# A change to a kernel

A Trainium2 kernel in Tile for eight cores. Each change is traced through the code before it is run; then its result is given, and at the end why.

## The inputs

From the reference program:

~~~python
D_MODEL = 1024
BATCH = 1
SEQ = 256
DEPTH = 2
DEC_BATCH = 1
DEC_SEQ = 1024
PAST_LEN = 256
GRID_W = 64
D_HYENA = 256
D_SCONV = 256
N_HEADS = 8
QK_NOPE = 64
QK_ROPE = 32
QK_DIM = QK_NOPE + QK_ROPE
V_DIM = 64
D_MLA = N_HEADS * V_DIM
D_MIX = D_HYENA + D_SCONV + D_MLA
Q_LORA = 256
KV_LORA = 128
ROPE_THETA = 10000.0
HY_EMB = 33
HY_BANDS = (HY_EMB - 1) // 2
HY_FF = 64
HY_FAST_DECAY = 0.3
HY_SLOW_DECAY = 1.5
HY_TARGET = 1e-2
HY_SHIFT = 0.05
D_FF = ((8 * D_MODEL) // 3 + 255) // 256 * 256
N_IN = 3 * D_HYENA + 3 * D_SCONV + Q_LORA + KV_LORA + QK_ROPE
EPS = 1e-6
Q_BLOCK = 128
kernel_name = 'hybrid_hyena_sconv_mla_diffusion_step'
~~~

The reference program's inputs, by name, type and shape, before any split over the cores:

~~~text
x_prompt: bfloat16 [1, 256, 1024]
x_sample: bfloat16 [1, 1024, 1024]
cache_ckv: bfloat16 [1, 2, 256, 128]
cache_kpe: bfloat16 [1, 2, 256, 32]
c: bfloat16 [1, 1024]
c_ctx: bfloat16 [1024]
w_mod: bfloat16 [2, 1024, 6144]
b_mod: bfloat16 [2, 6144]
g_norm1: bfloat16 [2, 1024]
w_in: bfloat16 [2, 1024, 1952]
hy_conv: bfloat16 [2, 3, 768]
hy_w1: bfloat16 [2, 33, 64]
hy_b1: bfloat16 [2, 64]
hy_freq: bfloat16 [2, 64]
hy_w2: bfloat16 [2, 64, 64]
hy_b2: bfloat16 [2, 64]
hy_w3: bfloat16 [2, 64, 512]
hy_bias: bfloat16 [2, 256]
sc_conv: bfloat16 [2, 3, 256]
g_q: bfloat16 [2, 256]
w_uq: bfloat16 [2, 256, 768]
g_kv: bfloat16 [2, 128]
w_ukv: bfloat16 [2, 128, 1024]
g_qh: bfloat16 [2, 96]
g_kh: bfloat16 [2, 96]
g_grp: bfloat16 [2, 1024]
w_out: bfloat16 [2, 1024, 1024]
g_norm2: bfloat16 [2, 1024]
w_ff_gate: bfloat16 [2, 1024, 2816]
w_ff_up: bfloat16 [2, 1024, 2816]
w_ff_down: bfloat16 [2, 2816, 1024]
~~~

## The kernel

This version passes the check below. Parts that the changes do not touch are left out, as marked.

~~~python
import math
import numpy as np
import ml_dtypes
import concourse.bass as bass
from concourse import mybir
F32 = mybir.dt.float32
BF = mybir.dt.bfloat16
HF = mybir.dt.float16
AF = mybir.ActivationFunctionType
ALU = mybir.AluOpType
AX = mybir.AxisListType
RG = [list(range(8))]
EPS = 1e-6
T = 160
# ... lines 15 to 42 left out
def rot_tabs(L):
    def tab(f):
# ... lines 45 to 47 left out
        st = np.concatenate([np.repeat(s[:, None], 32, 1), np.repeat(-c[:, None], 32, 1)], 1)
# ... lines 49 to 53 left out
def rope_tabs():
    L = 1024
# ... lines 56 to 61 left out
    st = np.stack([-s, s], 2).reshape(L, 32)
    return ct.astype(np.float32), st.astype(np.float32)
def kernel(tc, ins, outs):
    nc = tc.nc
    V, S, G, PE, SY = nc.vector, nc.scalar, nc.gpsimd, nc.tensor, nc.sync
# ... lines 67 to 94 left out
    with ExitStack() as es:
        cp = es.enter_context(tc.sbuf_pool(name="consts", bufs=1))
# ... lines 97 to 99 left out
        fp = fes.enter_context(tc.sbuf_pool(name="filt", bufs=1))
# ... lines 101 to 109 left out
        def bc(ap, shape):
            return ap.broadcast_to(shape)
# ... lines 112 to 115 left out
        def after(ins, other):
            tc.add_manual_dep(ins.ins, other.ins.name, mybir.DependencyInfo(mybir.DependencyClass.Sync, mybir.DependencyReason.DATA), reason="pacing")
# ... lines 118 to 126 left out
        SY.dma_start(out=crow[0:8, :], in_=ins["c"][0, :].rearrange("(a b) -> a b", b=128))
        SY.dma_start(out=crow[8:16, :], in_=ins["c_ctx"][:].rearrange("(a b) -> a b", b=128))
        ident = cp.tile([128, 128], BF, name="ident")
        G.dma_start(out=ident[:], in_=d_id[:, :])
        vrow = cp.tile([50, 128], BF, name="vrow")
        vrow2 = cp.tile([64, 128], BF, name="vrow2")
        def rows(ap):
            return ap.rearrange("l (a b) -> (l a) b", b=128)
        def load_wm(l, mid=None):
            ws = []
            for hh in range(2):
                w = fp.tile([128, 8, 384], BF, tag="wmod", name="wmod", bufs=2)
                bulk(w[:], ins["w_mod"][l][:, hh * 384:(hh + 1) * 384].rearrange("(k p) n -> p k n", p=128))
                ws.append(w)
                if mid is not None and hh == 0:
                    mid()
            return ws
        xin = fp.tile([128, 1024], BF, name="xin")
        xinp = fp.tile([32, 1024], BF, name="xinp")
        FL = {}
        def filter_loads_a():
            pr = FL["pr"] = fp.tile([128, 3], BF, name="prb")
            for i, nme in enumerate(("hy_b1", "hy_b2", "hy_freq")):
                S.dma_start(out=pr[:, i:i + 1], in_=ins[nme][:, :].rearrange("l (k o) -> (l k) o", o=1))
            w2b = FL["w2b"] = fp.tile([128, 64], BF, name="w2b")
            S.dma_start(out=w2b[:], in_=ins["hy_w2"][:, :, :].rearrange("l k c -> (l k) c"))
            zt = FL["zt"] = fp.tile([66, 1280], HF, name="zt")
            S.dma_start(out=zt[:], in_=d_z[:, :])
            w1 = FL["w1"] = fp.tile([66, 128], BF, name="w1b")
            for i in range(2):
                S.dma_start(out=w1[33 * i:33 * i + 33].rearrange("p (l c) -> p l c", l=2), in_=ins["hy_w1"][:, :, :].rearrange("l k c -> k l c"))
        def filter_loads_w():
            w3b = FL["w3b"] = fp.tile([128, 2, 32], BF, name="w3b")
            SY.dma_start(out=w3b[:], in_=ins["hy_w3"][:, :, :].rearrange("l k (h c) -> (l k) h c", h=2)[:, :, bass.ds(pid_sp * 32, 32)])
            win = FL["win"] = fp.tile([128, 10, 2, 32], F32, name="winw")
            SY.dma_start(out=win[:].rearrange("p k i c -> p (k i c)"), in_=d_win[bass.ds(pid_sp, 1)].rearrange("o p c -> (o p) c"))
            bia = FL["bia"] = fp.tile([128, 2, 32], BF, name="hbias")
            for l in range(2):
                SY.dma_start(out=bia[:, l], in_=ins["hy_bias"][l, :].partition_broadcast(128))
        def filter_loads_b():
            for i in range(2):
                SY.dma_start(out=csp[:, i], in_=d_csp[i].rearrange("(k p) f -> p k f", p=128))
                SY.dma_start(out=csrp[:, i, 0], in_=d_csrp[i])
        def later_loads():
            FL["rot"] = fp.tile([128, 5, 2, 128], F32, name="rot")
            for i in range(2):
                for a in range(0, 8, 4):
                    bulk(cs[:, i, a:a + 4], d_cs[i, a * 128:(a + 4) * 128].rearrange("(k p) f -> p k f", p=128), gate=GATE[0])
            bulk(FL["rot"][:], d_rot[:, :, :, :].rearrange("(k p) i b c -> p k i (b c)", p=128))
            for i in range(2):
                bulk(csr[:, i], d_csr[i].rearrange("(k p) f -> p k f", p=128))
        cs = cp.tile([128, 2, 8, 512], HF, name="cs")
        csp = cp.tile([128, 2, 2, 128], HF, name="csp")
        csr = cp.tile([128, 2, 4, 512], HF, name="csr")
        csrp = cp.tile([128, 2, 1, 128], HF, name="csrp")
        sgn = cp.tile([128, 1], F32, name="sgn")
        def load_win(l):
            wl = wi.tile([128, 8, 416], BF, tag="winl", name="winl", bufs=1)
            w = wi.tile([128, 8, 1536], BF, tag="win", name="win", bufs=1)
            src = ins["w_in"][l].rearrange("(k p) n -> p k n", p=128)
            def D(o, i):
                SY.dma_start(out=o, in_=i)
# ... lines 189 to 195 left out
        G.dma_start(out=vrow[32:44, :], in_=rows(ins["b_mod"][:, :]))
        G.dma_start(out=vrow[0:16, :], in_=rows(ins["g_norm1"][:, :]))
        G.dma_start(out=vrow[16:32, :], in_=rows(ins["g_norm2"][:, :]))
        G.dma_start(out=vrow[44:48, :], in_=rows(ins["g_q"][:, :]))
        G.dma_start(out=vrow[48:50, :], in_=ins["g_kv"][:, :])
        def load_x():
            SY.dma_start(out=xin[:], in_=ins["x_sample"][0])
            SY.dma_start(out=xinp[:], in_=ins["x_prompt"][0])
        WM0 = load_wm(0, load_x)
        SY.dma_start(out=sgn[:], in_=d_sgn[:, :])
        wl0 = wi.tile([128, 8, 416], BF, tag="winl", name="winl", bufs=1)
        w0 = wi.tile([128, 8, 1536], BF, tag="win", name="win", bufs=1)
# ... lines 208 to 213 stand in the diff
            SY.dma_start(out=uq[:], in_=ins["w_uq"][l].rearrange("(k p) n -> p k n", p=128))
            uqs.append(uq)
            w = cp.tile([128, 128], BF, name=f"ukv{l}")
            SY.dma_start(out=w[:], in_=ins["w_ukv"][l])
            wukv.append(w)
        gb = fp.tile([128, 2, 2, 96], BF, name="gqb")
        for l in range(2):
            SY.dma_start(out=gb[:, l, 0], in_=ins["g_qh"][l, :].partition_broadcast(128))
            SY.dma_start(out=gb[:, l, 1], in_=ins["g_kh"][l, :].partition_broadcast(128))
        mskt = cp.tile([128, 1], F32, name="mskt")
        SY.dma_start(out=mskt[:], in_=d_msk[bass.ds(pid_sp, 1)].rearrange("o p c -> (o p) c"))
        WIN0 = (wl0, w0)
# ... lines 226 to 229 left out
        csl = cp.tile([16, 128], HF, name="csl")
        S.activation(csl[:], crow[:], AF.Silu)
        ident16 = cp.tile([128, 128], HF, name="ident16")
        V.tensor_copy(ident16[:], ident[:])
        ors = cp.tile([128, 2], F32, name="ors")
        G.memset(ors[:], 1.0)
        orr = cp.tile([128, 2], F32, name="orr")
        ones = {}
        for n in (1024, 512, 256, 128):
            ones[n] = cp.tile([128, 128], BF, name=f"ones{n}")
            G.memset(ones[n][:], 1.0 / n)
        epst = {}
        for n in (1, 96, 128, 512):
            epst[n] = cp.tile([128, 1], F32, name=f"eps{n}")
            G.memset(epst[n][:], EPS * n)
        def table_log_exp():
            tc.keep_in_program_order(S.preload_act_table_set("natural_log_exp_and_others"))
# ... lines 247 to 250 left out
        G.memset(lat[:, 480:640], 0.0)
        gath = pp.tile([128, 10, LAT], HF, name="gath")
        G.memset(gath[:, 0, 672:704], 0.0)
        G.memset(gath[:, 9, 672:704], 0.0)
        zsend = pp.tile([128, 8, 64], HF, name="zsend")
        zrecv = pp.tile([128, 8, 64], HF, name="zrecv")
        ysend = pp.tile([128, 8, 64], HF, name="ysend")
        yrecv = pp.tile([128, 8, 64], HF, name="yrecv")
# ... lines 259 to 263 left out
        cT = cp.tile([128, 8, 2], HF, name="cT")
        vec = cp.tile([128, 114], F32, name="vec")
# ... lines 266 to 276 left out
        gat = cp.tile([128, 16], F32, name="gat")
        modp = cp.tile([128, 2, 12], F32, name="modp")
        modg = cp.tile([128, 2, 8, 12], F32, name="modg")
        mods, Ab = [None, None], [None, None]
        MODP = {}
        def mod_own(l, wm):
# ... lines 283 to 287 left out
            MODP[l] = V.tensor_tensor(out=modp[:, l, :].rearrange("p (m g) -> p m g", g=2), in0=pm[:, 0:12].rearrange("p (m g) -> p m g", g=2),
                            in1=bc(vec[:, 102 + 6 * l:108 + 6 * l].unsqueeze(2), [128, 6, 2]), op=ALU.add)
        def mod_gather(l):
            with tc.collective(replica_groups=RG, shared_outs=[modg[:, l]], sems=1) as cc:
                (rv,) = cc.sems
                inc = cc.remote_dma_broadcast_einops(modg[:, l], modp[:, l], remote_sem=rv, repeat="R p f -> S p R f")
                cc.wait_inc(rv, inc, acquire=[modg[:, l]])
# ... lines 295 to 297 left out
        def mod_put(l):
            md = cp.tile([128, 6, 8, 2], F32, name=f"mod{l}")
            GATE["mod", l] = V.tensor_copy(md[:].rearrange("p a b g -> p (a b g)"), modg[:, l].rearrange("p r f -> p (r f)"))
            ab = cp.tile([128, 2, 8, 2], F32, name=f"ab{l}")
            for i, (si, gi) in enumerate(((1, 0), (4, 16))):
                V.scalar_tensor_tensor(out=ab[:, i], in0=md[:, si], scalar=1.0,
                                       in1=bc(vec[:, gi + 8 * l:gi + 8 * l + 8].unsqueeze(2), [128, 8, 2]), op0=ALU.add, op1=ALU.mult)
            mods[l], Ab[l] = md, ab
        x = pp.tile([128, 8, T], F32, name="x")
        def squares_new():
            return wk.tile([128, 8, T], BF, tag="sq", name="sq", bufs=1)
        sq = squares_new()
        def norm_ms(sq):
# ... lines 311 to 313 left out
            rstd = wk.tile([128, T], F32, tag="rstd", name="rstd", bufs=2)
            rstd_of(rstd[:], ms[:, 0:T])
            return rstd
        def warm(n):
            p = P()
            for _ in range(n):
                PE.matmul(p[:, 0:128], ones[1024][:], ones[1024][:], start=True, stop=True)
        kfs = []
        def filt_mlp():
            w2f = fp.tile([128, 128], BF, name="w2f")
            prf = fp.tile([128, 3], F32, name="prf")
            G.memset(w2f[:], 0.0)
            V.tensor_copy(prf[:], FL["pr"][:])
            V.tensor_scalar(prf[:, 2:3], prf[:, 2:3], 1.0 / (2 * math.pi), None, ALU.mult)
            FL["w2f"], FL["prf"], FL["h"] = w2f, prf, FL["zt"]
            yield
            V.tensor_copy(w2f[0:64, 0:64], FL["w2b"][0:64])
            V.tensor_copy(w2f[64:128, 64:128], FL["w2b"][64:128])
            yield
        def filt_stage(st):
            MAGIC = 12582912.0
            prf, cur = FL["prf"], FL["h"]
            lw = FL["w2f"] if st else FL["w1"]
            u = fp.tile([128, 1280], F32, tag="fu", name="fu")
            n1 = fp.tile([128, 1280], F32, tag="fn", name="fn")
            hn = fp.tile([128, 1280], HF, tag="fh", name="fh", bufs=2)
            FL["h"] = hn
            ch = ((0, 512), (512, 1024), (1024, 1280))
# ... lines 342 to 348 stand in the diff
            for a, b in ch:
                V.tensor_tensor(out=u[:, a:b], in0=u[:, a:b], in1=n1[:, a:b], op=ALU.subtract)
            yield
            for a, b in ch:
                S.activation(hn[:, a:b], u[:, a:b], AF.Sin, scale=2 * math.pi * (1.0 - 1e-6))
        def filt_taps(l):
            hw = fp.tile([128, 10, 2, 32], F32, tag="hw", name="hw")
            q = slice(64 * l, 64 * l + 64)
            for a, n in ((0, 8), (8, 2)):
                p = P()
                for k in range(n):
# ... lines 360 to 368 stand in the diff
            ki = cp.tile([128, 5, 2, 2, 32], HF, name=f"ki{l}")
            for a, nj, f0, nf, mat in ((0, 8, 0, 4, cs), (8, 2, 4, 1, csp)):
                tmps = []
                for i in range(2):
                    p = P()
                    for f in range(nf):
                        for k in range(nj):
                            PE.matmul(p[:, f * 128:(f + 1) * 128], mat[:, i, k, f * 128:(f + 1) * 128], pm2[:, a + k].rearrange("p b c -> p (b c)"), start=(k == 0), stop=(k == nj - 1))
                        yield
                    t_ = fp.tile([128, 512], F32, tag="kt", name="kt", bufs=2)[:].rearrange("p (f c) -> p f c", f=4)
                    V.tensor_tensor(out=t_[:, 0:nf], in0=p[:, 0:nf * 128].rearrange("p (f c) -> p f c", c=128), in1=FL["rot"][:, f0:f0 + nf, i], op=ALU.mult)
                    tmps.append(t_)
                kk = fp.tile([128, 4, 2, 2, 32], F32, tag="kk", name="kk")
                V.tensor_tensor(out=kk[:, 0:nf].rearrange("p f b h c -> p f (b h c)"), in0=tmps[0][:, 0:nf], in1=tmps[1][:, 0:nf], op=ALU.add)
                for b in range(2):
                    V.scalar_tensor_tensor(out=kr[:, f0:f0 + nf, b], in0=bc(FL["bia"][:, l].unsqueeze(1), [128, nf, 32]), scalar=1.0 / (nf * 256), in1=kk[:, 0:nf, b, 0], op0=ALU.mult, op1=ALU.add)
                    for i in range(2):
                        G.tensor_scalar(ki[:, f0:f0 + nf, i, b], kk[:, 0:nf, b, 1], 1.0 if i != b else -1.0, None, ALU.mult)
            kfs.append((kr, ki))
        cr = cond_rows()
        next(cr)
        fm = filt_mlp()
        next(fm)
        st0 = filt_stage(0)
        next(st0)
        next(st0)
        next(cr)
        for _ in st0:
            pass
        warm(16)
        next(fm)
# ... lines 400 to 402 left out
            PE.transpose(pxp[:, k * 32:(k + 1) * 32], xinp[:, k * 128:(k + 1) * 128], ident[0:32, 0:32])
        V.tensor_copy(x[:, :, 0:128], pxs[:].rearrange("p (k t) -> p k t", k=8))
        V.tensor_copy(x[:, :, 128:160], pxp[:, 0:256].rearrange("p (k t) -> p k t", k=8))
        for q in range(2):
            S.activation(sq[:, 4 * q:4 * q + 4], x[:, 4 * q:4 * q + 4], AF.Square)
        for _ in mod_own(0, WM0):
            pass
        mod_put0 = mod_gather(0)
# ... lines 411 to 426 stand in the diff
        sx_ms = norm_ms(sq)
        warm(40)
        def norm_h(rstd, a, b, early=None):
            h = wk.tile([128, 8, T], HF, tag="h", name="h", bufs=1)
            xn = wk.tile([128, 8, T], HF, tag="xn", name="xn", bufs=1)
# ... lines 432 to 452 stand in the diff
            for t_ in range(8):
                g = gath[:, 1 + t_]
                o = (t_ % 4) * 96
                PE.matmul(kb[t_ // 4][:, o:o + 64], g[:, 320:448], wukv[l][:, 0:64], start=True, stop=True)
                PE.matmul(kb[t_ // 4][:, o + 64:o + 96], g[0:32, 480:608], ident[0:32, 0:32], start=True, stop=True)
            for t_ in range(8):
                g = gath[:, 1 + t_]
                for k in range(2):
# ... lines 461 to 465 left out
            AK = wk.tile([128, 768], F32, tag="mix", name="AK")[:].rearrange("p (t c) -> p t c", t=8)
            jk = wk.tile([128, 3, T], BF, tag="sql", name="jk")[:].rearrange("p a b -> p (a b)")[:, 0:384].rearrange("p (t c) -> p t c", t=4)
            rk = wk.tile([128, 8], F32, tag="qr1", name="rk")
            rq = wk.tile([128, 8], F32, tag="qr0", name="rq")
            for b in range(2):
                S.activation(AK[:, 4 * b:4 * b + 4], kv[b], AF.Square)
                V.tensor_reduce(rk[:, 4 * b:4 * b + 4], AK[:, 4 * b:4 * b + 4], AX.X, ALU.add)
            rstd_of(rk[:], rk[:], 96)
            return kv, qv, vb, AK, jk, rk, rq
        def project_in(l, rstd, WIN):
            wl, W = WIN
            if l == 0:
                h = norm_h(rstd, None, None, early=mod_put0)
            else:
                h = norm_h(rstd, Ab[l][:, 0], mods[l][:, 0])
# ... lines 481 to 490 left out
            if l == 0:
                next(st1)
            sql = wk.tile([128, 3, T], BF, tag="sql", name="sql")
            S.activation(sql[:].rearrange("p a b -> p (a b)"), pl[:, 0:480], AF.Square)
            msl = P()
            for i in range(2):
                PE.matmul(msl[:, 0:T], ones[256][:], sql[:, i], start=(i == 0), stop=(i == 1))
            PE.matmul(msl[:, T:2 * T], ones[128][:], sql[:, 2], start=True, stop=True)
            S.copy(lat[0:32, 480:640], pk[0:32, 0:T])
# ... lines 500 to 509 stand in the diff
                                       in1=rl[:, 0 if i < 2 else 1], op0=ALU.mult, op1=ALU.mult)
            with tc.collective(replica_groups=RG, shared_outs=[gath[:]], sems=1) as cc:
                (rv,) = cc.sems
                inc = cc.remote_dma_broadcast_einops(gath[:, 1:9, :], lat[:], remote_sem=rv, repeat="R p f -> S p R f")
# ... lines 514 to 534 stand in the diff
                    V.tensor_copy(bh[:, :, 0:2], gl[:, :, 1:4:2])
                    V.tensor_copy(bh[:, :, 2:4], gr_[:, :, 0:4:2])
                    banks = front_mm(l)
                p = P()
                for i in range(3):
                    t_ = 3 * g3 + i
                    for k in range(8):
                        PE.matmul(p[:, i * T:(i + 1) * T], W[:, k, t_ * 128:(t_ + 1) * 128], h[:, k, :], start=(k == 0), stop=(k == 7))
                pvw = p[:, 0:480].rearrange("p (a t) -> p a t", a=3)
                def evac(g3=g3, pvw=pvw):
                    S.copy(ub[:, 3 * g3:3 * g3 + 3, 1:129], pvw[:, :, 0:128])
                    V.tensor_copy(ub[:, 3 * g3:3 * g3 + 3, 131:163], pvw[:, :, 128:160])
                if g3 < 3:
# ... lines 548 to 559 left out
            return ub, edges, (*banks, evac)
        G.memset(zsend[:], 0.0)
        G.memset(ysend[:], 0.0)
        G.memset(osend[:], 0.0)
        G.memset(KT[96:128, :], 0.0)
        G.memset(KT[96:97, :], 1.0)
        G.memset(QT[96:128, :], 0.0)
        G.memset(VA[:, :, 64:65], 1.0)
        gqk, M1, M2 = [], [], []
        def gains():
            for l in range(2):
                gf = cp.tile([128, 2, 96], F32, name=f"gqk{l}")
# ... lines 572 to 575 left out
                gqk.append(gf)
            V.tensor_scalar(gkv[:], vec[:, 100:102], 128 ** 0.5, None, ALU.mult)
        def rope_tables():
            for l in range(2):
                gf = gqk[l]
                m1 = cp.tile([128, 2, 8, 32], F32, name=f"m1_{l}")
                m2 = cp.tile([128, 2, 8, 32], F32, name=f"m2_{l}")
                for j in (1, 0):
                    G.tensor_tensor(out=m1[:, j], in0=rope[:, :, 0], in1=bc(gf[:, j, 64:96].unsqueeze(1), [128, 8, 32]), op=ALU.mult)
                    for h in range(2):
                        for a in range(2):
                            o = a * 16 + h * 8
                            oo = a * 16 + (1 - h) * 8
                            G.tensor_tensor(out=m2[:, j, :, o:o + 8], in0=rope[:, :, 1, o:o + 8],
                                            in1=bc(gf[:, j, 64 + oo:72 + oo].unsqueeze(1), [128, 8, 8]), op=ALU.mult)
                M1.append(m1)
                M2.append(m2)
# ... lines 593 to 599 stand in the diff
            rstd_of(rsc[:], rsc[:], 128)
            cn = fp.tile([128, 4, 128], HF, name="cn")
            V.tensor_tensor(out=cn[:], in0=ck[:], in1=bc(rsc[:].unsqueeze(2), [128, 4, 128]), op=ALU.mult)
            yield
            ptc = PH()
            for t_ in range(4):
                PE.transpose(ptc[:, t_ * 128:(t_ + 1) * 128], cn[:, t_], ident16[:])
            for l in range(2):
                S.activation(cxT[:, 2 * l:2 * l + 2], ptc[:, l * 256:(l + 1) * 256].rearrange("p (t c) -> p t c", t=2), AF.Copy, scale=gkv[:, l:l + 1])
            yield
        def plain_norm(src, n, l, js, name):
            a = wk.tile([128, 768], F32, tag="mix", name="pna")[:, 0:384].rearrange("p (t c) -> p t c", t=4)
            r = wk.tile([128, 4], F32, tag="pnr", name="pnr")
            o = wk.tile([128, 8, T], HF, tag="ymix", name="pno")[:].rearrange("p a b -> p (a b)")[:, 0:384].rearrange("p (t c) -> p t c", t=4)
            S.activation(a[:, 0:n], src, AF.Square)
            V.tensor_reduce(r[:, 0:n], a[:, 0:n], AX.X, ALU.add)
            rstd_of(r[:, 0:n], r[:, 0:n], 96)
            V.tensor_tensor(out=a[:, 0:n], in0=src, in1=bc(r[:, 0:n].unsqueeze(2), [128, n, 96]), op=ALU.mult)
            for i, j in enumerate(js):
                V.tensor_tensor(out=o[:, 2 * i:2 * i + 2], in0=a[:, 2 * i:2 * i + 2], in1=bc(gqk[l][:, j].unsqueeze(1), [128, 2, 96]), op=ALU.mult)
            return o
        def context_keys(l):
            pm = P()
            for i in range(2):
                PE.matmul(pm[:, i * 96:i * 96 + 64], cxT[:, 2 * l + i], wukv[l][:, 0:64], start=True, stop=True)
                PE.matmul(pm[:, i * 96 + 64:i * 96 + 96], ident[:], ckp[:, 2 * l + i], start=True, stop=True)
# ... lines 626 to 634 left out
        pm2s = []
        UB0, EDGE0, BANK0 = project_in(0, sx_ms, WIN0)
        pm2_0 = pm2s[0]
        rope_tables()
        hand0.__exit__(None, None, None)
        def conv(dst, src, base, tile_i, stride, E=None):
# ... lines 641 to 645 left out
            E.scalar_tensor_tensor(out=dst, in0=src[:, 1:163], scalar=wv(1), in1=dst, op0=ALU.mult, op1=ALU.add)
            E.scalar_tensor_tensor(out=dst, in0=src[:, 2:164], scalar=wv(2), in1=dst, op0=ALU.mult, op1=ALU.add)
        def front(l, open_wa, banks, ub, edges):
            puts = [edges(0)]
            kv, qv, vb, AK, jk, rk, rq, evac = banks
            AQ = wk.tile([128, 2, T], F32, tag="rl", name="AQ")[:].rearrange("p a b -> p (a b)")[:, 0:256].rearrange("p (t c) -> p t c", t=8)
            OK = wk.tile([128, 8, T], HF, tag="ymix", name="OK")[:].rearrange("p a b -> p (a b)")[:, 0:768].rearrange("p (t c) -> p t c", t=8)
            OQ = wk.tile([128, 8, T], HF, tag="xn", name="OQ", bufs=1)[:].rearrange("p a b -> p (a b)")[:, 0:768].rearrange("p (t c) -> p t c", t=8)
# ... lines 654 to 658 left out
            for b in range(2):
                V.tensor_tensor(out=AK[:, 4 * b:4 * b + 4], in0=kv[b], in1=bc(rk[:, 4 * b:4 * b + 4].unsqueeze(2), [128, 4, 96]), op=ALU.mult)
# ... lines 661 to 663 left out
            def rope(j, a, o):
# ... lines 665 to 669 left out
                G.tensor_tensor(out=t1, in0=a, in1=M1[l][:, j], op=ALU.mult)
# ... lines 671 to 675 left out
                if j:
                    V.tensor_tensor(out=o[:, :, 0:64], in0=AK[:, :, 0:64], in1=bc(gqk[l][:, 1, 0:64].unsqueeze(1), [128, 8, 64]), op=ALU.mult)
                V.tensor_tensor(out=o[:, :, 64:96], in0=t1, in1=t2, op=ALU.add)
# ... lines 679 to 708 left out
            wa = open_wa()
            zp4 = wa.tile([128, 2, 128], HF, tag="zp4", name="zp4")
            glp = wa.tile([128, 5, 256], HF, tag="glp", name="glp")
# ... lines 712 to 714 left out
            def hyena_in():
# ... lines 716 to 725 left out
                with tc.collective(replica_groups=RG, shared_outs=[zrecv[:]], sems=1) as cc:
                    (rv,) = cc.sems
                    inc = cc.remote_dma_broadcast_einops(zrecv[:], zsend[:], remote_sem=rv, rearrange="R p S f -> S p R f")
                    cc.wait_inc(rv, inc, acquire=[zrecv[:]])
                yield
            return wa, cv, hyena_in, glp
        def prompt_qkv(l, wa, glp):
            pm = P()
            for i in range(2):
                c = slice(i * 128, (i + 1) * 128)
                PE.matmul(pm[:, i * 96:i * 96 + 64], glp[:, 2, c], wukv[l][:, 0:64], start=True, stop=True)
                PE.matmul(pm[:, i * 96 + 64:i * 96 + 96], glp[0:32, 3, c], ident[0:32, 0:32], start=True, stop=True)
                for k in range(2):
                    PE.matmul(pm[:, 192 + i * 96:288 + i * 96], glp[:, k, c], uqs[l][:, k, :], start=(k == 0), stop=(k == 1))
                PE.matmul(pm[:, 384 + i * 64:448 + i * 64], glp[:, 2, c], wukv[l][:, 64:128], start=True, stop=True)
            o = wk.tile([128, 8, T], HF, tag="ymix", name="pno")[:].rearrange("p a b -> p (a b)")[:, 0:384].rearrange("p (t c) -> p t c", t=4)
            a = wk.tile([128, 768], F32, tag="mix", name="pna")[:, 0:384].rearrange("p (t c) -> p t c", t=4)
            r = wk.tile([128, 4], F32, tag="pnr", name="pnr")
            src = pm[:, 0:384].rearrange("p (t c) -> p t c", t=4)
            for i in range(4):
                S.activation(a[:, i], src[:, i], AF.Square, accum_out=r[:, i:i + 1])
            S.copy(VA[:, 8:10, 0:64], pm[:, 384:512].rearrange("p (t c) -> p t c", t=2))
            rstd_of(r[:], r[:], 96)
            for i in range(4):
                S.activation(a[:, i], src[:, i], AF.Copy, scale=r[:, i:i + 1])
            for i, j in enumerate((1, 0)):
                G.tensor_tensor(out=o[:, 2 * i:2 * i + 2], in0=a[:, 2 * i:2 * i + 2], in1=bc(gqk[l][:, j].unsqueeze(1), [128, 2, 96]), op=ALU.mult)
            yield
            pt = PH()
            for i in range(4):
                PE.transpose(pt[0:96, i * 128:(i + 1) * 128], o[:, i, :], ident16[:])
            S.copy(KT[0:96, 1024:1280], pt[0:96, 0:256])
            S.copy(QT[0:96, 1024:1280], pt[0:96, 256:512])
# ... lines 759 to 782 left out
        def attend(half, wa):
            q0 = 512 * half
            if half < 2:
                ks = list(range(8)) + [10, 11]
                o = ACC()
                pend = []
                def pv():
                    ki, t_, pt_ = pend.pop(0)
                    for i in range(4):
                        PE.matmul(o[:, i * 65:(i + 1) * 65], pt_[:, i * 128:(i + 1) * 128], VA[:, t_, :], start=(ki == 0 and i == 0), stop=(ki == len(ks) - 1 and i == 3), skip_group_check=True)
                for ki, t_ in enumerate(ks):
                    p = P()
                    PE.matmul(p[:, 0:512], KT[:, t_ * 128:(t_ + 1) * 128], QT[:, q0:q0 + 512], start=True, stop=True)
                    pt_ = wa.tile([128, 512], HF, tag="pt", name="pt", bufs=4)
                    S.activation(pt_[:], p[:, 0:512], AF.Exp)
                    pend.append((ki, t_, pt_))
                    if len(pend) > 3:
                        pv()
                    yield
                while pend:
                    pv()
                yield
                ov = o[:, 0:260].rearrange("p (s c) -> p s c", s=4)
                rec = wa.tile([128, 4, 1], F32, tag="rec", name="rec", bufs=2)
                V.reciprocal(rec[:], ov[:, :, 64:65])
                V.tensor_tensor(out=osend[:, 4 * half:4 * half + 4, 0:64], in0=ov[:, :, 0:64], in1=bc(rec[:], [128, 4, 64]), op=ALU.mult)
                return
            pts = []
            for t_ in (8, 9):
                p = P()
                PE.matmul(p[:, 0:256], KT[:, t_ * 128:(t_ + 1) * 128], QT[:, q0:q0 + 256], start=True, stop=True)
                pt_ = wa.tile([128, 256], HF, tag="pt2", name="pt2", bufs=2)
                S.activation(pt_[:, 0:256], p[:, 0:256], AF.Exp)
                pts.append((pt_, t_))
                yield
            for hh in range(2):
                o = ACC()
                for i in range(4):
                    s_ = 4 * hh + i
                    for ki, (pt_, t_) in enumerate(pts):
                        PE.matmul(o[0:32, i * 65:(i + 1) * 65], pt_[:, s_ * 32:(s_ + 1) * 32], VA[:, t_, :], start=(ki == 0), stop=(ki == 1))
                ov = o[0:32, 0:260].rearrange("p (s c) -> p s c", s=4)
                rec = wa.tile([128, 4, 1], F32, tag="rec", name="rec", bufs=2)
                V.reciprocal(rec[0:32], ov[:, :, 64:65])
                V.tensor_tensor(out=osend[0:32, 4 * hh:4 * hh + 4, 64:128], in0=ov[:, :, 0:64], in1=bc(rec[0:32], [32, 4, 64]), op=ALU.mult)
        def long_conv_in(l, wa, banks):
            zx = wa.tile([128, 1024], HF, tag="zx", name="zx")[:].rearrange("p (r a c) -> p r a c", r=8, a=2)
            S.copy(zx[:, :, :, 0:32], zrecv[:].rearrange("p r (a c) -> p r a c", a=2))
            S.activation(zx[:, :, :, 32:64], zrecv[:].rearrange("p r (a c) -> p r a c", a=2), AF.Copy, scale=sgn[:])
            yield
            for pr_i, (n, mat) in enumerate(((4, cs), (1, csp))):
                p = banks[pr_i] = (ACC if pr_i == 0 else P)()
                for f in range(n):
                    for i in range(2):
                        for k in range(8):
                            lt = mat[:, i, k if n == 4 else k // 4, f * 128:(f + 1) * 128]
                            PE.matmul(p[:, (2 * f + i) * 64:(2 * f + i + 1) * 64], lt, zx[:, k, pr_i], start=(k == 0), stop=(k == 7))
                    yield
# ... lines 841 to 854 left out
        def long_conv_out(l, wa, Ys):
            for pr_i, (n, mat) in enumerate(((4, cs), (1, csp))):
# ... lines 857 to 873 left out
                yb = wa.tile([128, 8, 32], F32, tag="yb", name="yb")
                S.activation(yb[0:m], pvw[:, :, 1], AF.Copy, scale=sgn[0:m, :])
                V.tensor_tensor(out=ysend[0:m, :, oc:oc + 32], in0=pvw[:, :, 0], in1=yb[0:m], op=ALU.add)
                yield
        def pool_conv(dst, src, base, stride, tmp):
            for tap in range(3):
                c = base + tap * stride
                w = bc(vec[:, c:c + 2].unsqueeze(2), [128, 2, 162])
                G.tensor_tensor(out=tmp if tap else dst, in0=src[:, :, tap:tap + 162], in1=w, op=ALU.mult)
                if tap:
                    G.tensor_tensor(out=dst, in0=dst, in1=tmp, op=ALU.add)
        def short_conv(l, ub, cv, res):
# ... lines 886 to 888 left out
            G.tensor_tensor(out=pc_[:], in0=ub[:, 8:10], in1=ub[:, 10:12], op=ALU.mult)
# ... lines 890 to 892 left out
            mix = wk.tile([128, 768], F32, tag="mix", name="mix")[:, 0:4 * T].rearrange("p (a t) -> p a t", a=4)
            for c0, c1, uo in ((0, 128, 0), (128, 160, 130)):
                G.tensor_tensor(out=mix[:, 2:4, c0:c1], in0=sc[:, :, uo:uo + c1 - c0], in1=ub[:, 6:8, uo + 1:uo + 1 + c1 - c0], op=ALU.mult)
            ymix = wk.tile([128, 8, T], HF, tag="ymix", name="ymix")
            sqm = wk.tile([128, 4, T], BF, tag="sqm", name="sqm")
            rgs = {}
            def grp_norm_a(j):
                V.tensor_tensor(out=sqm[:, 2 * j:2 * j + 2], in0=mix[:, 2 * j:2 * j + 2], in1=mix[:, 2 * j:2 * j + 2], op=ALU.mult)
# ... lines 901 to 903 left out
                rg = rgs[j] = wk.tile([128, T], F32, tag="rstd", name="rg", bufs=2)
                rstd_of(rg[:], msg[:, 0:T])
            def grp_norm_b(j):
                rg = rgs[j]
                for i in range(2):
                    c = 32 + 8 * l + 2 * j + i
                    V.scalar_tensor_tensor(out=ymix[:, 2 * j + i], in0=mix[:, 2 * j + i], scalar=vec[:, c:c + 1], in1=rg[:], op0=ALU.mult, op1=ALU.mult)
            res.extend([ymix, mix, grp_norm_a, grp_norm_b])
# ... lines 912 to 922 left out
        for l in range(2):
            md, ab = mods[l], Ab[l]
            if l == 0:
                ub, edges, banks = UB0, EDGE0, BANK0
            else:
                wi_es = ExitStack()
                wi = wi_es.enter_context(tc.sbuf_pool(name="winp1", bufs=1, side="right", reuse_waits="tile"))
                WIN = load_win(1)
                with tc.manual_schedule(engines={ET.PE, ET.DVE, ET.Activation}):
                    ub, edges, banks = project_in(1, norm_ms(sq), WIN)
# ... lines 933 to 941 left out
            wa, cv, hyena_in, glp = front(l, open_wa, banks, ub, edges)
            hand.__exit__(None, None, None)
            hand = tc.manual_schedule(engines={ET.PE, ET.DVE, ET.Activation, ET.Pool})
            hand.__enter__()
            hy = hyena_in()
            if l == 0:
                d0, mo = filt_dft(0, pm2_0), mod_own(1, WM1)
                fa = {n: [d0] for n in range(12)}
                for n in range(6, 12):
                    fa[n].append(mo)
            else:
# ... lines 953 to 968 stand in the diff
                fb[1].extend([d0, d0])
            if l == 0:
                for _ in mo:
                    pass
            put1 = scores_max(1, wa, fb)
# ... lines 974 to 1002 stand in the diff
            next(at2)
            next(at2)
            py = PH()
            yc = wa.tile([128, 2, 256], HF, tag="yc", name="yc")
            V.tensor_copy(yc[:, 0].rearrange("p (r c) -> p r c", r=8), yrecv[:, :, 0:32])
            V.tensor_copy(yc[0:32, 1].rearrange("p (r c) -> p r c", r=8), yrecv[0:32, :, 32:64])
            for j in range(2):
                PE.transpose(py[:, j * T:j * T + 128], yc[:, 0, j * 128:(j + 1) * 128], ident16[:])
                PE.transpose(py[:, j * T + 128:(j + 1) * T], yc[0:32, 1, j * 128:(j + 1) * 128], ident16[0:32, 0:32])
            pyv = py[:, 0:2 * T].rearrange("p (j t) -> p j t", j=2)
            V.tensor_tensor(out=mix[:, 0:2, 0:128], in0=pyv[:, :, 0:128], in1=cv[:, 0:2, 0:128], op=ALU.mult)
            V.tensor_tensor(out=mix[:, 0:2, 128:160], in0=pyv[:, :, 128:160], in1=cv[:, 0:2, 130:162], op=ALU.mult)
            for _ in at1:
                pass
            for _ in at2:
                pass
            with tc.collective(replica_groups=RG, shared_outs=[orecv[:]], sems=1) as cc:
                (rv,) = cc.sems
                inc = cc.remote_dma_broadcast_einops(orecv[:], osend[:], remote_sem=rv, rearrange="R p S f -> S p R f")
                cc.wait_inc(rv, inc, acquire=[orecv[:]])
            on = wa.tile([128, 1024], HF, tag="zx", name="on")[:].rearrange("p (i c) -> p i c", i=2)
            def own_attn_norm():
                osq = wa.tile([128, 512], F32, tag="hyA", name="osq", bufs=1)[:, 0:512].rearrange("p (r c) -> p r c", r=8)
                osp = wa.tile([128, 512], F32, tag="hyB", name="osp", bufs=1)[0:32, 0:512].rearrange("p (r c) -> p r c", r=8)
# ... lines 1027 to 1031 left out
            grp_norm_a(0)
            grp_norm_b(0)
            if l == 0:
                for _ in range(5):
                    next(d1)
            own_attn_norm()
            if l == 0:
                for _ in d1:
                    pass
                fes.close()
                wf = es.enter_context(tc.sbuf_pool(name="ffw", bufs=1, reuse_waits="tile"))
            wo = wf.tile([128, 8, 1024], BF, tag="wo", name="wo", bufs=1)
            for i in range(2):
                bulk(wo[:, 4 * i:4 * i + 4], ins["w_out"][l][512 * i:512 * i + 512].rearrange("(k p) n -> p k n", p=128), gate=GATE[l])
            GU, WD = [], []
            for g in range(11):
                c = slice(g * 256, (g + 1) * 256)
                w = wf.tile([128, 8, 2, 256], BF, tag="gu", name="gu", bufs=4)
                D = bulk if g < 4 else (lambda o, i: SY.dma_start(out=o, in_=i))
                D(w[:, :, 0], ins["w_ff_gate"][l][:, c].rearrange("(k p) n -> p k n", p=128))
                D(w[:, :, 1], ins["w_ff_up"][l][:, c].rearrange("(k p) n -> p k n", p=128))
                GU.append(w)
                w = wf.tile([128, 2, 1024], BF, tag="wd", name="wd", bufs=4)
                D(w[:], ins["w_ff_down"][l][c, :].rearrange("(k p) n -> p k n", p=128))
                WD.append(w)
# ... lines 1057 to 1059 left out
            for k in (2, 3, 0, 1):
                for m in range(8):
                    PE.matmul(acc_of(m), wo[:, k, m * 128:(m + 1) * 128], ymix[:, k], start=(k == 2 and m < 3), stop=False, skip_group_check=True)
# ... lines 1063 to 1066 left out
            for j in range(4):
                c = 8 * l + 4 + j
                if j % 2:
                    V.tensor_scalar(ymix[:, 4 + j], po[:, j * T:(j + 1) * T], gat[:, c:c + 1], None, ALU.mult)
                else:
                    S.activation(ymix[:, 4 + j], po[:, j * T:(j + 1) * T], AF.Copy, scale=gat[:, c:c + 1])
            hand.__exit__(None, None, None)
            sq = squares_new()
            for m in range(8):
                for k in (4, 5, 6, 7):
                    PE.matmul(acc_of(m), wo[:, k, m * 128:(m + 1) * 128], ymix[:, k], start=False, stop=(k == 7), skip_group_check=True)
                for c0, c1, g in GR:
                    V.scalar_tensor_tensor(out=x[:, m, c0:c1], in0=acc_of(m)[:, c0:c1], scalar=md[:, 2, m, g:g + 1], in1=x[:, m, c0:c1], op0=ALU.mult, op1=ALU.add)
# ... lines 1080 to 1122 left out
                fin = wk.tile([128, 8, T], BF, tag="xn", name="fin", bufs=1)
# ... lines 1124 to 1139 left out
        with tc.collective(replica_groups=RG, shared_outs=[f[:] for f in fg] + fgp, sems=6) as cc:
            ops = [(fg[0][:], fs[:, 0]), (fg[1][:], fs[:, 1]), (fgp[0], fsp[:, 0]), (fg[2][:], fs[:, 2]), (fg[3][:], fs[:, 3]), (fgp[1], fsp[:, 1])]
            incs = [cc.remote_dma_broadcast_einops(d, s_, remote_sem=cc.sems[i], repeat="R p f -> S p R f") for i, (d, s_) in enumerate(ops)]
            for i, (d, s_) in enumerate(ops):
                cc.wait_inc(cc.sems[i], incs[i], acquire=[d])
# ... lines 1145 to 1150 left out
~~~

## The check

Each version is built for the chip and then run in the instruction-level simulator with its race detector on. The run must end, and the outputs must be finite and agree with the reference within bounds. A version can fail by a data race, a semaphore race, a deadlock, NaN or inf, wrong values, a read of memory that it has not written, or a refusal by the build. The simulator fills memory that was never written with NaN and refuses most reads of bytes that still belong to an earlier tile. Tile gives a tile its slot at its first write; tiles of one tag take their slots in the order in which the code first writes them, while other ready work may be reordered; a deadlock over slots is found when the kernel is built. The race detector takes semaphore waits and drains, with what follows from them, as order. Queue order serves between TensorE's matmuls and transposes, except in the row-tile case below; on another engine it does not order a compute instruction's write after an earlier compute instruction's read, whatever the distance. It also counts as data races, when nothing orders them, two engines on one PSUM bank and 32-partition quadrant, reads included; two matmuls from different row tiles of one tiling mode into one bank and quadrant; and two Pool instructions in which different Q7 cores both read or both write the same 16 partitions, the cores being counted from each operand's start partition. A wait on an engine's compute instruction covers its earlier compute instructions. Most reads of SBUF or PSUM bytes last written under another tensor's name are refused, padding included.

## Change 1, to the kernel above

~~~diff
--- before.py
+++ after.py
@@ -208,6 +208,13 @@
         win_src0 = ins["w_in"][0].rearrange("(k p) n -> p k n", p=128)
         filter_loads_w()
         SY.dma_start(out=wl0[:], in_=win_src0[:, :, 1536:1952])
+        ckp = cp.tile([128, 4, 32], BF, name="ckp")
+        SY.dma_start(out=ckp[:], in_=ins["cache_kpe"][0].rearrange("l (t p) c -> p (l t) c", p=128))
+        ck = fp.tile([128, 4, 128], BF, name="ck")
+        SY.dma_start(out=ck[:], in_=ins["cache_ckv"][0].rearrange("l (t p) c -> p (l t) c", p=128))
+        SY.dma_start(out=vrow2[0:16, :], in_=rows(ins["g_grp"][:, :]))
+        SY.dma_start(out=vrow2[16:52, :], in_=ins["hy_conv"][:, :, :].rearrange("l t (a b) -> (l t a) b", b=128))
+        SY.dma_start(out=vrow2[52:64, :], in_=ins["sc_conv"][:, :, :].rearrange("l t (a b) -> (l t a) b", b=128))
         uqs, wukv = [], []
         for l in range(2):
             uq = cp.tile([128, 2, 96], BF, name=f"uq{l}")
@@ -342,7 +349,8 @@
             for a, b in ch:
                 p = P()
                 PE.matmul(p[:, 0:b - a], lw[:], cur[:, a:b], start=True, stop=True)
-                V.tensor_scalar(u[:, a:b], p[:, 0:b - a], prf[:, st:st + 1], prf[:, 2:3], ALU.add, ALU.mult)
+                g_ = V.tensor_scalar(u[:, a:b], p[:, 0:b - a], prf[:, st:st + 1], prf[:, 2:3], ALU.add, ALU.mult)
+                FL.setdefault(("gate", st), g_)
             yield
             for a, b in ch:
                 V.tensor_scalar(n1[:, a:b], u[:, a:b], MAGIC, -MAGIC, ALU.add, ALU.add)
@@ -360,9 +368,9 @@
                     PE.matmul(p[:, k * 64:(k + 1) * 64], FL["h"][q, (a + k) * 128:(a + k + 1) * 128], FL["w3b"][q].rearrange("k h c -> k (h c)"), start=True, stop=True)
                 V.tensor_tensor(out=hw[:, a:a + n], in0=p[:, 0:n * 64].rearrange("p (k h c) -> p k h c", k=n, h=2), in1=FL["win"][:, a:a + n], op=ALU.mult)
             pm2 = fp.tile([128, 10, 2, 64], HF, tag="pm2", name="pm2", bufs=2)
-            V.tensor_tensor(out=pm2[:, :, 0, 0:32], in0=hw[:, :, 0], in1=hw[:, :, 1], op=ALU.add)
-            V.tensor_tensor(out=pm2[:, :, 0, 32:64], in0=hw[:, :, 0], in1=hw[:, :, 1], op=ALU.subtract)
-            V.tensor_scalar(pm2[:, :, 1], pm2[:, :, 0], sgn[:], None, ALU.mult)
+            G.tensor_tensor(out=pm2[:, :, 0, 0:32], in0=hw[:, :, 0], in1=hw[:, :, 1], op=ALU.add)
+            G.tensor_tensor(out=pm2[:, :, 0, 32:64], in0=hw[:, :, 0], in1=hw[:, :, 1], op=ALU.subtract)
+            G.tensor_scalar(pm2[:, :, 1], pm2[:, :, 0], sgn[:], None, ALU.mult)
             return pm2
         def filt_dft(l, pm2):
             kr = cp.tile([128, 5, 2, 32], HF, name=f"kr{l}")
@@ -411,16 +419,8 @@
         st1 = filt_stage(1)
         next(st1)
         table_log_exp()
-        tiny = SY.dma_start(out=vrow2[0:16, :], in_=rows(ins["g_grp"][:, :]))
-        after(tiny, MODP[0])
-        SY.dma_start(out=vrow2[16:52, :], in_=ins["hy_conv"][:, :, :].rearrange("l t (a b) -> (l t a) b", b=128))
-        SY.dma_start(out=vrow2[52:64, :], in_=ins["sc_conv"][:, :, :].rearrange("l t (a b) -> (l t a) b", b=128))
         for a in range(0, 1536, 384):
-            after(SY.dma_start(out=w0[:, :, a:a + 384], in_=win_src0[:, :, a:a + 384]), tiny)
-        ckp = cp.tile([128, 4, 32], BF, name="ckp")
-        SY.dma_start(out=ckp[:], in_=ins["cache_kpe"][0].rearrange("l (t p) c -> p (l t) c", p=128))
-        ck = fp.tile([128, 4, 128], BF, name="ck")
-        SY.dma_start(out=ck[:], in_=ins["cache_ckv"][0].rearrange("l (t p) c -> p (l t) c", p=128))
+            after(SY.dma_start(out=w0[:, :, a:a + 384], in_=win_src0[:, :, a:a + 384]), FL["gate", 1])
         rope = fp.tile([128, 8, 2, 32], F32, name="rope")
         SY.dma_start(out=rope[:], in_=d_rope[:, :, :].rearrange("(k p) i c -> p k i c", p=128))
         filter_loads_b()
@@ -432,21 +432,23 @@
             def xmul(q):
                 k2 = slice(2 * q, 2 * q + 2)
                 V.tensor_tensor(out=xn[:, k2, 0:128], in0=x[:, k2, 0:128], in1=bc(rstd[:, 0:128].unsqueeze(1), [128, 2, 128]), op=ALU.mult)
-            V.tensor_tensor(out=xn[:, :, 128:160], in0=x[:, :, 128:160], in1=bc(rstd[:, 128:160].unsqueeze(1), [128, 8, 32]), op=ALU.mult)
+            G.tensor_tensor(out=xn[:, :, 128:160], in0=x[:, :, 128:160], in1=bc(rstd[:, 128:160].unsqueeze(1), [128, 8, 32]), op=ALU.mult)
+            xmul(0)
+            xmul(1)
             if early is not None:
-                for q in range(4):
-                    xmul(q)
+                xmul(2)
+                xmul(3)
                 early()
                 a, b = Ab[0][:, 0], mods[0][:, 0]
-            V.tensor_tensor(out=xn[:, :, 128:160], in0=xn[:, :, 128:160], in1=bc(a[:, :, 1:2], [128, 8, 32]), op=ALU.mult)
-            V.tensor_tensor(out=h[:, :, 128:160], in0=xn[:, :, 128:160], in1=bc(b[:, :, 1:2], [128, 8, 32]), op=ALU.add)
+            G.tensor_tensor(out=xn[:, :, 128:160], in0=xn[:, :, 128:160], in1=bc(a[:, :, 1:2], [128, 8, 32]), op=ALU.mult)
+            G.tensor_tensor(out=h[:, :, 128:160], in0=xn[:, :, 128:160], in1=bc(b[:, :, 1:2], [128, 8, 32]), op=ALU.add)
             for q in range(4):
-                if early is None:
-                    xmul(q)
                 k = 2 * q
                 V.tensor_scalar(h[:, k, 0:128], xn[:, k, 0:128], a[:, k, 0:1], b[:, k, 0:1], ALU.mult, ALU.add)
                 k = 2 * q + 1
                 S.activation(h[:, k, 0:128], xn[:, k, 0:128], AF.Identity, scale=a[:, k, 0:1], bias=b[:, k, 0:1])
+                if early is None and q < 2:
+                    xmul(q + 2)
             return h
         def front_mm(l):
             kb, qb, vb = [P(), P()], [ACC(), ACC()], ACC()
@@ -500,10 +502,6 @@
             S.copy(lat[:, 640:672], pl[:, 448:480])
             rl = wk.tile([128, 2, T], F32, tag="rl", name="rl")
             rstd_of(rl[:].rearrange("p a b -> p (a b)"), msl[:, 0:2 * T])
-            if l == 0:
-                for _ in st1:
-                    pass
-                table_log_exp()
             for i in range(3):
                 gcol = 96 + 2 * l + i if i < 2 else 100 + l
                 GATE[l] = V.scalar_tensor_tensor(out=lat[:, i * T:(i + 1) * T], in0=pl[:, i * T:(i + 1) * T], scalar=vec[:, gcol:gcol + 1],
@@ -514,21 +512,25 @@
                 cc.wait_inc(rv, inc, acquire=[gath[:]])
             ub = wk.tile([128, 12, 164], HF, tag="ub", name="ub")
             for g3 in range(4):
-                if l == 0 and g3 == 1:
+                if l == 0 and g3 == 0:
                     gains()
                     cl = context_latents()
                     next(cl)
-                    pm2s.append(filt_taps(0))
-                if l == 0 and g3 == 2:
-                    next(cl)
+                if l == 0 and g3 == 1:
                     pvb = PB()
                     PE.transpose(pvb[:, 0:64], vrow2[:, :], ident[0:64, 0:64])
                     V.tensor_copy(vec[:, 32:96], pvb[:, 0:64])
                     V.tensor_scalar(gat[:], vec[:, 32:48], 512 ** 0.5, None, ALU.mult)
+                    next(cl)
                     ckeys_put = context_keys(0)
+                if l == 0 and g3 == 2:
+                    ckeys_put()
+                    for _ in st1:
+                        pass
+                    table_log_exp()
                 if g3 == 3:
                     if l == 0:
-                        ckeys_put()
+                        pm2s.append(filt_taps(0))
                     bh = wk.tile([128, 8, 4], HF, tag="bh", name="bh")
                     gl = gath[:, bass.ds(pid_v, 1), 672:704].rearrange("p o (k c) -> p (o k) c", c=4)
                     gr_ = gath[:, bass.ds(pid_v + 2, 1), 672:704].rearrange("p o (k c) -> p (o k) c", c=4)
@@ -593,7 +595,7 @@
         gkv = cp.tile([128, 2], F32, name="gkv")
         cxT = cp.tile([128, 4, 128], HF, name="cxT")
         def context_latents():
-            sqc = fp.tile([128, 1280], F32, tag="fu", name="sqc")[:, 0:512].rearrange("p (t c) -> p t c", t=4)
+            sqc = fp.tile([128, 1280], F32, tag="fn", name="sqc")[:, 0:512].rearrange("p (t c) -> p t c", t=4)
             S.activation(sqc, ck[:], AF.Square)
             rsc = fp.tile([128, 4], F32, name="rsc")
             V.tensor_reduce(rsc[:], sqc, AX.X, ALU.add)
@@ -953,16 +955,18 @@
                 fa = {n: [] for n in range(12)}
             fa[5] = [hy]
             fa[7].append(hy)
+            pq, at0 = prompt_qkv(l, wa, glp), attend(0, wa)
+            fa[9].append(pq)
             put0 = scores_max(0, wa, fa)
             res = []
             scg = short_conv(l, ub, cv, res)
             banks, Ys = {}, []
-            lci, pq, at0 = long_conv_in(l, wa, banks), prompt_qkv(l, wa, glp), attend(0, wa)
+            lci = long_conv_in(l, wa, banks)
             mul = long_conv_mul(l, wa, banks, Ys)
             lco = long_conv_out(l, wa, Ys)
             fb = {n: [] for n in range(12)}
-            for n, gs in {0: [put0, scg], 1: [lci], 2: [at0], 3: [lci, at0], 4: [lci, at0], 5: [lci, at0], 6: [lci, at0], 7: [lci, at0],
-                          8: [mul, pq, at0], 9: [mul, at0], 10: [at0], 11: [pq, at0]}.items():
+            for n, gs in {0: [scg], 1: [lci], 2: [put0, pq], 3: [lci, at0], 4: [lci, at0], 5: [lci, at0], 6: [lci, at0], 7: [lci, at0],
+                          8: [mul, at0], 9: [mul, at0], 10: [at0], 11: [at0]}.items():
                 fb[n].extend(gs)
             if l == 0:
                 fb[0].append(d0)
@@ -974,29 +978,30 @@
             if l == 0:
                 for _ in d0:
                     pass
-            next(lco)
             for _ in pq:
                 pass
+            next(scg)
+            ymix, mix, grp_norm_a, grp_norm_b = res
             put2 = scores_max(2, wa, {})
+            next(lco)
             next(put1)
-            next(lco)
             for _ in at0:
                 pass
-            next(scg)
-            for _ in lco:
-                pass
-            with tc.collective(replica_groups=RG, shared_outs=[yrecv[:]], sems=1) as cc:
-                (rv,) = cc.sems
-                inc = cc.remote_dma_broadcast_einops(yrecv[:], ysend[:], remote_sem=rv, rearrange="R p S f -> S p R f")
-                cc.wait_inc(rv, inc, acquire=[yrecv[:]])
-            next(put2)
-            ymix, mix, grp_norm_a, grp_norm_b = res
             at1, at2 = attend(1, wa), attend(2, wa)
             for n in range(10):
                 next(at1)
+                if n in (1, 2, 3):
+                    next(lco)
                 if n == 3:
+                    with tc.collective(replica_groups=RG, shared_outs=[yrecv[:]], sems=1) as cc:
+                        (rv,) = cc.sems
+                        inc = cc.remote_dma_broadcast_einops(yrecv[:], ysend[:], remote_sem=rv, rearrange="R p S f -> S p R f")
+                        cc.wait_inc(rv, inc, acquire=[yrecv[:]])
+                if n == 4:
+                    next(put2)
+                if n == 5:
                     grp_norm_a(1)
-                if n == 6:
+                if n == 8:
                     grp_norm_b(1)
             if l == 0:
                 d1 = filt_dft(1, filt_taps(1))
~~~

### Trace

1. The diff, hunk by hunk.
 - Loads: `ckp`, `ck` and the three `vrow2` loads move up to just after `wl0`, all on SY.
 - `filt_stage`: the first V instruction of each stage is stored under `FL["gate", st]`.
 - `filt_taps`: the three `pm2` instructions go from V to G.
 - After `next(st1)`: `tiny` goes, and the four `w0` DMAs gate on `FL["gate", 1]`.
 - `norm_h`: the prompt columns 128:160 go to G, and `xmul` is reordered.
 - `project_in`: draining `st1` moves from before the `lat` writes to g3 == 2. `gains` and the first `cl` step go to g3 == 0, `vrow2` and `context_keys` to g3 == 1, `ckeys_put` to g3 == 2, `filt_taps(0)` to g3 == 3.
 - `sqc`: tag `fu` becomes `fn`.
 - Layer loop: `pq` steps at fa[9] and fb[2], `put0` at fb[2], `at0` from fb[3].
 - Tail: `scg` finishes earlier, and `lco`, the `yrecv` collective, `put2` and `grp_norm_*(1)` run inside the `at1` loop.

2. Moved loads. `vrow2` is allocated as [64, 128]; the DMAs write partitions 0:16, 16:52 and 52:64, so all 64 are covered and none overlap. The transpose `PE.transpose(pvb[:, 0:64], vrow2[:, :], ident[0:64, 0:64])` comes later in the code. `ck` and `ckp` keep shape, pool and name, so space does not change. These closures read the names only when called, after both assignments.

3. The gate. Is `FL["gate", 1]` set when it is read? `next(st1)` runs the first chunk loop, and `FL.setdefault(("gate", st), g_)` stores chunk 0's instruction under ("gate", 1). The `w0` loop follows it. Can the wait close a cycle on SY? That V instruction needs `w2f`, `prf` and stage 0's `hn`. `w2b`, `pr` and `zt` are loaded by `S.dma_start`, so none of these inputs waits behind the `w0` DMAs. Dropping `tiny` removes a pacing edge only; the matmuls that read `w0` still depend on its writes.

4. `pm2` on G. `hw` is F32 in SBUF, `pm2` HF in SBUF, `sgn` a [128, 1] F32 SBUF scalar. No operand is in PSUM, which the Trainium skill forbids to GpSimd; the PSUM product `p` is still read by V into `hw`. All three instructions start at partition 0 and span 128, so each core keeps its own 16 partitions. The third reads what the first two wrote, and Tile tracks that dependency. `hw` has one slot; `filt_taps(1)` writes it long after G's reads in `filt_taps(0)`, with a release wait.

5. `norm_h`. Early path: xmul(0), (1), (2), (3), then `early()` and `a, b = ...`, all before the G line that uses `a[:, :, 1:2]`. Other path: xmul(0), xmul(1); trip q=0 uses planes 0 and 1, then xmul(2) writes 4 and 5; q=1 uses 2 and 3, then xmul(3) writes 6 and 7; q=2 uses 4 and 5; q=3 uses 6 and 7. Each plane is written before use. G touches columns 128:160, V and S touch 0:128, so bytes are disjoint. `x`, `rstd`, `Ab`, `mods`, `xn` and `h` are SBUF. The matmuls over `h[:, k, :]` need both engines' writes, and the tile dependencies carry that.

6. Does the late Sin lose `u`? `st1` has two yields. The first `next` fills `u`. The second, in `project_in`, writes `n1` and `u - n1`. The rest, at g3 == 2, reads `u` into `hn`. Between them `context_latents` writes `sqc`. Under `fu`, with the pool's one slot, that would demand the slot of a `u` whose reader comes later in the hand-ordered stream. The diff retags it `fn`: `n1`'s last reader is the subtraction of the second step, before g3 == 0. Both tags hold [128, 1280] F32. No later tile takes `fu` in the printed lines.

7. Data order across the g3 loop.
 - g3 == 0: `gains()` writes `gkv` from `vec[:, 100:102]`, columns of the kind the `lat` scaling has already read (`gcol` up to 100), and appends `gqk`.
 - g3 == 1: `vec[:, 32:96]`, then the second `cl` step writes `cxT`, then `context_keys(0)` reads it. The order holds.
 - g3 == 2: `ckeys_put()`, then Sin, then `table_log_exp()`. The Sin load is followed by the preload again, so later Ln/Exp work is served.
 - g3 == 3: `filt_taps(0)` reads `FL["h"]`, written by the Sin of g3 == 2. `pm2s[0]` is read after `project_in` returns.
 The two P tiles of `filt_taps` are read at once by V, before `front_mm` takes its held banks, so they add no lasting holder.

8. `pq` early. `prompt_qkv` reads `glp`; `hy` has stepped at fa[5] and fa[7], before fa[9], and the front has returned. It writes KT, QT columns 1024:1280 and VA tiles 8 and 9, which `attend` uses only for t_ 8 and 9, in half 2. `scores_max(2)` still follows `for _ in pq`. At fa[9], `d0` may hold a P bank in layer 0; `pm` is read in the same step, so it needs one free slot. The P pool's size and `scores_max` are left out, so that count cannot be formed; nothing printed shows it short.

9. `mix` and `ymix`. `pna`/`pno` and the long-lived `mix`/`ymix` share wk tags. Could the long-lived pair now come first? Formerly `pq` finished before the second `next(scg)`; now `for _ in pq` still stands just above `next(scg)`. AK and OK are uses of `front`, before fa. The first `scg` step still runs at fb[0], and formerly `pq` also started after it, at fb[8]; an earlier `pq` cannot worsen that pair. `res` is read after the second step, as formerly.

10. `put0` at fb[2]. Its writes must precede `at0`, which starts at fb[3]: yes. The tiles of scores 0 and 1 now overlap for longer. Formerly scores 1 and 2 already overlapped, since `next(put1)` came after `scores_max(2)`. The tags inside are left out. `lci` keeps steps 1, 3 to 7, six, matching its yields 1 + 4 + 1. `mul` keeps 8 and 9. `at0` is drained before `at1`, so `pt`'s four slots do not mix.

11. `lco` in the `at1` loop. Formerly it had two steps and a full drain; now four steps: one before `put1`, then n = 1, 2, 3. The collective follows the fourth, so `ysend` must be finished there. Each of the two trips ends in a printed `yield`; whether each has exactly one more lies in the left-out middle. Fewer than four would raise at trace time; more would send `ysend` incomplete. Two per trip fits the former pair of `next(lco)` with work between them, but is not shown. Its PSUM: one bank may stand across `at1` steps, with `at1`'s `o`.

12. Tail order. `yrecv` is read by `yc` after the `at1` loop, after the collective's `wait_inc`. `next(put2)` at n == 4 precedes the first `next(at2)`. `grp_norm_a(1)` at 5 and `b(1)` at 8 follow `scg`'s writes of `mix[:, 2:4]`. `b(1)` reads `rgs[1]` from `a(1)`; `rstd` has two slots.

13. Weighing. No printed line shows a fault. The riskiest new access is `sqc` while `u` still awaits Sin, closed by the `fn` tag. The open points are the yield count of `lco` and the PSUM and `scores_max` tags, all in left-out lines. The forecast is a pass, with a build refusal, a deadlock over slots or wrong values as the remainder.

Verdict before the run: it passes the check (chance of passing: 77 in 100).

### Result

The version passed the check.

## Why change 1 passed

A near version deadlocked:

~~~text
concourse.bass_interp.DeadlockException: Deadlock detected!
Tile sqc_541 (needed by I-542, InstActivation from kernel.py::599) is waiting for a slot of tag 'fu' of pool 'filt' (bufs=1); all of that tag's slots are held by fu_362.
If the tiles on a line above must be live at the same time, raise bufs= for their tag or give some of them another tag.
Core 0, ins I-544, InstTensorReduce from kernel.py::601 deadlocked waiting for instruction I-542, InstActivation from kernel.py::599 to complete in instruction I-544
Core 0, ins I-545, InstActivation from kernel.py::255 deadlocked waiting for instruction I-544, InstTensorReduce from kernel.py::601 to complete in instruction I-545
[cut]
~~~

From that version to this one:

~~~diff
--- before.py
+++ after.py
@@ -596,5 +596,5 @@
         cxT = cp.tile([128, 4, 128], HF, name="cxT")
         def context_latents():
-            sqc = fp.tile([128, 1280], F32, tag="fu", name="sqc")[:, 0:512].rearrange("p (t c) -> p t c", t=4)
+            sqc = fp.tile([128, 1280], F32, tag="fn", name="sqc")[:, 0:512].rearrange("p (t c) -> p t c", t=4)
             S.activation(sqc, ck[:], AF.Square)
             rsc = fp.tile([128, 4], F32, name="rsc")
~~~

The easiest place to break was the delayed `Sin`. Before the change `project_in` ran `for _ in st1:` to its end before `context_latents`, so `u` had its last read before `sqc` took tag `fu`. The change moves that drain to `g3 == 2`, while the first `next(cl)` moves to `g3 == 0`. So `sqc` is first written while `S.activation(hn[:, a:b], u[:, a:b], AF.Sin, ...)` still has to read `u`.

Tag `fu` of pool `filt` has `bufs=1`. In the near version `sqc` kept that tag. Its message says sqc_541, needed by I-542, waits for a slot held by fu_362, and that I-544 and I-545 wait behind it. In the printed code the only read of that `u` still to come is the `Sin`, which the code places after I-542 on the same engine. That it cannot move ahead of I-542 rests on the hand-ordered stream that `hand0.__exit__` closes after `project_in`; its opening is not printed, and the rest of the message is cut.

The rule comes from the message and the check's text: a tile gets its slot at its first write, and a one-slot tag serves one live tile.

The new line `tag="fn", name="sqc"` takes `n1`'s slot instead. The last reader of `n1` is `in1=n1[:, a:b], op=ALU.subtract`, which `next(st1)` before `sql` has already issued. Shape [128, 1280] F32 is the same, so no space is added.

On a chip. No chip run of this version is shown, and a pass in the simulator leaves that open.

The trace in hindsight. The forecast was right. Step 6 decided it: it named `u` still waiting for `Sin`, and the retag to `fn`, which is what the near version's message shows from the other side.

Step 8 could not form the PSUM slot count because `P` and `scores_max` are left out; step 10 left the tags inside `scores_max` open; step 11 took four yields in `lco`, two per trip, as the fit and said that this was not shown. The pass shows that no slot deadlock follows, that `next(lco)` can be called four times, and that `ysend` is complete enough for the reference. Step 9's statement about an earlier `pq` rested partly on left-out lines of `short_conv`; the pass settles that too.

To carry over. When a tile's last read is moved later in a hand-ordered stream, list the tiles of the same one-slot tag first written in between, and check that any tag they move to has had its last reader by then.
